# A change to a kernel

A Trainium2 kernel in raw Bass. Each change is traced through the code before it is run; then its result is given, and at the end why.

## The inputs

From the reference program:

~~~python
D_MODEL = 1024
BATCH = 1
SEQ = 512
DEPTH = 1
HG_HEADS = 8
HG_DK = 128
HG_DV = D_MODEL // HG_HEADS
HG_CHUNK = 32
NSA_HEADS = 8
NSA_GROUPS = 2
NSA_REP = NSA_HEADS // NSA_GROUPS
NSA_DK = 128
NSA_DV = 128
CMP_BLOCK = 32
CMP_STRIDE = 16
CMP_HIDDEN = 128
SLC_BLOCK = 64
SLC_TOPK = 16
WINDOW = 512
Q_BLOCK = 64
FORCE_SCORE = 1e4
REL_BUCKETS = 32
REL_MAX_DIST = 128
N_GROUPS = 4
EXP_PER_GROUP = 8
N_EXPERTS = N_GROUPS * EXP_PER_GROUP
TOPK_IN_GROUP = 2
D_EXPERT = D_MODEL // 2
MOE_BLOCK = 128
ALPHA = (2 * DEPTH) ** 0.25
BETA = (8 * DEPTH) ** -0.25
SPLITS = (HG_HEADS * HG_DK, HG_HEADS * HG_DK, HG_HEADS * HG_DV, HG_HEADS * HG_DV,
          NSA_HEADS * NSA_DK,
          NSA_GROUPS * NSA_DK, NSA_GROUPS * NSA_DV,
          NSA_GROUPS * NSA_DK, NSA_GROUPS * NSA_DV,
          NSA_GROUPS * NSA_DK, NSA_GROUPS * NSA_DV,
          3 * NSA_HEADS, D_MODEL, D_MODEL)
D_IN = sum(SPLITS)
ATTN_HEADS = 8
HEAD_DIM = 64
ATTN_WIDTH = ATTN_HEADS * HEAD_DIM
def setup_inputs(seed=0):
    out = dict(first_inputs(seed))
    for name, value in second_inputs(seed + 1).items():
        if name != "x":
            out[name + "_2"] = value
    return out
def setup_inputs(seed=0):
    import zlib
    import numpy as np
    out = dict(_drawn_inputs(seed))
    spreads = {}
    factors = {'b_in': 5.132,
     'hg_lb_logits': 3.791,
     'hg_norm_w': 4.41,
     'cmp_pos_k': 8.0,
     'cmp_w1_k': 3.522,
     'cmp_b1_k': 8.0,
     'cmp_w2_k': 3.661,
     'cmp_pos_v': 5.787,
     'cmp_b1_v': 8.0,
     'rel_bias': 2.907,
     'router_grp_b': 8.0,
     'router_exp_b': 5.01,
     'norm_mix_g_2': 8.0,
     'norm_ffn_g_2': 5.503,
     'norm_final_g_2': 2.893,
     'b_fgate_2': 8.0,
     'b_router_group_2': 8.0,
     'b_router_expert_2': 8.0}
    for name, (base, spread) in spreads.items():
        noise = np.random.default_rng([zlib.crc32(name.encode()), seed]).standard_normal(out[name].shape)
        drawn = base * np.exp(spread * noise) if base else spread * noise
        out[name] = __import__('jax').numpy.asarray(drawn.astype(out[name].dtype))
    for name, factor in factors.items():
        out[name] = (out[name] * factor).astype(out[name].dtype)
    return out
~~~

## The kernel

This version passes the check below. Parts that the changes do not touch are left out, as marked.

~~~python
from contextlib import ExitStack
import concourse.bass as bass
import numpy as np
from concourse import mybir
F32 = mybir.dt.float32
I32 = mybir.dt.int32
U32 = mybir.dt.uint32
ALU = mybir.AluOpType
ACT = mybir.ActivationFunctionType
AX = mybir.AxisListType
P = 128
SEQ = 512
D = 1024
TC = SEQ // P
KC = D // P
HEADS = 8
HG_CHUNK = 32
# ... lines 18 to 31 left out
N_EXP = N_GRP * PER_GRP
SLOTS = 64
PASSES = SEQ // SLOTS
PAIRS = N_EXP // 2
# ... lines 36 to 51 left out
def pack_consts():
# ... lines 53 to 55 left out
    ident = (p == j)
    before = (p < j)
# ... lines 58 to 64 left out
    first = np.broadcast_to(np.arange(N_EXP, 0, -1)[None, :], (P, N_EXP))
# ... lines 66 to 87 left out
    at, out = 0, {}
# ... lines 89 to 92 left out
class Kit:
# ... lines 94 to 99 left out
    def sb(self, ctx, name, shape, dt=F32):
        return ctx.enter_context(self.nc.sbuf_tensor(name, shape, dt))
# ... lines 102 to 107 left out
    def sem(self, ctx, name):
        if not any(owner is ctx for owner, _ in self.owned):
            self.owned.append((ctx, []))
            ctx.callback(self.stage_over, ctx)
        handle = self.nc.alloc_semaphore(name=name)
        next(sems for owner, sems in self.owned if owner is ctx).append(handle)
        return handle
# ... lines 115 to 132 left out
    def const(self, name, a=0, b=None):
        at, n = self.const_at[name]
        return self.consts[:, at + a:at + (n if b is None else b)]
class RestOfModulation:
# ... lines 137 to 145 left out
        self.loaded = k.dma_sems["rest_loaded"]
# ... lines 147 to 155 left out
        at, n = self.LATE[group]
# ... lines 157 to 162 left out
    def multiply(self, dve, batch):
        first = isinstance(batch, int) and batch == 0
# ... lines 165 to 177 left out
        at, n = self.LATE[group]
# ... lines 179 to 192 left out
class Opening:
    def __init__(self, k, ctx, rest, spare, area, banks, bias_banks):
        self.k, self.rest = k, rest
        own = area[:].rearrange("p (k a d) -> p k a d", a=2, d=D)
        self.wm = [spare[:].rearrange("p k s -> p (k s)")[:, j * 2 * D:(j + 1) * 2 * D].rearrange("p (a d) -> p a d", a=2)
                   for j in range(2)] + [own[:, j] for j in range(KC - 2)]
# ... lines 199 to 206 left out
        self.shift = k.sb(ctx, "ln0_shift", [P, TC])
# ... lines 208 to 212 left out
        self.c_loaded = [k.sem(ctx, f"first_c_loaded{a}") for a in range(2)]
        self.x_loaded = [k.sem(ctx, f"first_x_loaded{c}") for c in range(TC)]
# ... lines 215 to 220 stand in the diff
        self.dev_ready = k.sem(ctx, "ln0_dev_ready")
# ... lines 222 to 231 left out
        self.consts_loaded, self.rows_loaded = k.dma_sems["consts_loaded"], k.dma_sems["rows_loaded"]
        self.stored, self.spread = k.dma_sems["bias_stored"], k.dma_sems["bias_spread"]
# ... lines 234 to 240 stand in the diff
        sp.dma_start(k.cols[:], k.i["cols"]).then_inc(self.cols_loaded, 16)
# ... lines 242 to 248 stand in the diff
        both_parts(2)
        slices.send_one(sp, 2)
# ... lines 251 to 256 stand in the diff
        for w, name in ((k.w_router, "w_router"), (k.w_router_2, "w_router_2")):
            sp.dma_start(w[:], k.i[name]).then_inc(k.dma_sems["router_loaded"], 16)
    def gpsimd(self, pool):
# ... lines 260 to 264 left out
        pool.wait_ge(self.sig_ready, 1)
# ... lines 266 to 268 left out
        pool.wait_ge(self.sig_ready, 2)
        rest.load(pool, 0)
        pool.tensor_tensor(rest.acts[:, 1, :], rest.acts[:, 1, :], self.sig[:, 1, :], ALU.mult).then_inc(self.acts_ready, 1)
    def spread_bias(self, pool):
        pool.wait_ge(self.stored, 16)
        for h in range(HEADS):
            pool.dma_start(self.k.bias_spread[h], self.k.bias_rows[h:h + 1, :].broadcast_to([P, BT_ROW])).then_inc(self.spread, 16)
    def tensor(self, pe, project):
        k, ps = self.k, self.ps
        pe.wait_ge(self.onehot_loaded, 16)
# ... lines 279 to 285 stand in the diff
                last = pe.transpose(ps[kc % 4][:, c * P:(c + 1) * P], k.xn[:, c, kc * P:(kc + 1) * P], k.const("ident"))
            last.then_inc(self.turned, 1)
        for kc in range(2):
            turned(kc)
        for kc in range(KC):
# ... lines 291 to 307 left out
        for kc in range(KC):
# ... lines 309 to 313 left out
    def vector(self, dve):
# ... lines 315 to 320 left out
        for c in range(TC):
            dve.wait_ge(self.x_loaded[c], 16)
# ... lines 323 to 332 left out
        dve.scalar_tensor_tensor(out=self.shift[:], in0=mv[:, :, 0], scalar=-1.0, in1=self.rstd[:], op0=ALU.mult, op1=ALU.mult).then_inc(self.shift_ready, 1)
        dve.wait_ge(self.acts_ready, 1)
# ... lines 335 to 340 stand in the diff
            dve.tensor_tensor(k.mod_first[:, kc, :], self.raw[:, kc, :], self.b1[:, kc, :], ALU.add).then_inc(self.mod_ready, 1)
# ... lines 342 to 345 left out
class SlicesAhead:
    def __init__(self, k, ctx, tag, count, source, inside=None):
# ... lines 348 to 351 left out
        self.loaded = [k.sem(ctx, f"{tag}_loaded{n}") for n in range(count)]
        self.source = source
# ... lines 354 to 358 left out
def persistent(k, ctx):
    k.consts = k.sb(ctx, "consts", [P, k.n_consts])
    k.cols = k.sb(ctx, "cols", [P, k.n_cols])
    k.rows = k.sb(ctx, "rows", [P, k.n_rows])
    k.x = k.sb(ctx, "x", [P, TC, D])
    k.xn_at = k.here()
    k.xn = k.sb(ctx, "xn", [P, TC, D])
    k.hT_at = k.here()
    k.hT = k.sb(ctx, "hT", [P, KC, SEQ])
    k.mod_first = k.sb(ctx, "mod_first", [P, KC, 2])
# ... lines 369 to 378 left out
    k.kept_rows = [k.nc.dram_tensor(f"kept_rows{n}", [SEQ, D], F32, kind="Internal").ap() for n in range(2)]
# ... lines 380 to 383 left out
def recurrence(k, gate, squares, first_slices, rest, key_slices, proj):
# ... lines 385 to 387 left out
    with ExitStack() as ctx:
# ... lines 389 to 407 left out
        S = {n: k.sem(ctx, "hg_" + n) for n in names}
        slices = "qfgv"
        S.update({"loaded_" + a: first_slices.loaded[s] for s, a in enumerate(slices)})
        with nc.Block() as block:
# ... lines 412 to 423 left out
            def _(pe):
# ... lines 425 to 466 left out
                def scores_and_updates(n, first):
# ... lines 468 to 477 left out
                    for c in range(TC):
                        for r in range(QC):
                            rows = slice(r * HG_CHUNK, (r + 1) * HG_CHUNK)
# ... lines 481 to 567 left out
            def _(dve):
# ... lines 569 to 602 left out
                def keep_values(n, first):
# ... lines 604 to 606 left out
                    dve.tensor_tensor(v_tok, proj[1][:, :].rearrange("p (c e) -> p c e", e=P),
                                      v_bias[:, bass.ts(n, P)].unsqueeze(1).broadcast_to([P, TC, P]), ALU.add).then_inc(S["v_kept"], 1)
# ... lines 609 to 611 left out
                    dve.wait_ge(S["enb_ready"], n + 1)
                    dve.tensor_tensor(k_in[:], key, enb, ALU.mult).then_inc(S["kin_ready"], 1)
# ... lines 614 to 619 stand in the diff
                decayed(0, True)
                rest.multiply(dve, 0)
# ... lines 622 to 651 left out
class HeadNorm:
    def __init__(self, k, ctx, gate, squares):
        self.k, self.gate, self.squares = k, gate, squares
# ... lines 655 to 669 left out
    def scale(self, act, h):
# ... lines 671 to 697 left out
def key_values(k, kvT, v_tok, gates, k_cmp, v_cmp, rest, ahead, gate, squares, queries, q_projected, pair, send_tables):
# ... lines 699 to 704 left out
    with ExitStack() as ctx:
        ahead.add_compression(ctx)
        w, w_loaded = ahead.slices.w, ahead.slices.loaded
# ... lines 708 to 724 left out
        S = {n: k.sem(ctx, "kv_" + n) for n in names}
# ... lines 726 to 882 left out
        S = {n: k.sem(ctx, "at_" + n) for n in names}
# ... lines 884 to 1136 left out
    def __init__(self, src, sums, last=None):
# ... lines 1138 to 1150 left out
        w, loaded = first_slices.w, first_slices.loaded
# ... lines 1152 to 1156 left out
        source = (hidden, hidden, Halves(ohT, own[0]), Halves(onT, own[1]))
# ... lines 1158 to 1160 left out
        S = {n: k.sem(ctx, f"mg_{n}") for n in names.split()}
# ... lines 1162 to 1301 left out
KB = 1024
SLOT = 16 * KB
N_SLOTS = 9
SMALL = 2048
NOWHERE = 4096
class Map:
# ... lines 1308 to 1314 left out
    def at(self, name, offset, shape, dt=F32):
        self.count += 1
        return self.k.nc.alloc_sbuf_tensor_at(f"{name}_{self.count}", shape, dt, offset=offset)
# ... lines 1318 to 1321 left out
    def slot(self, name, s, shape):
# ... lines 1323 to 1328 left out
        self.loaded = [k.sem(ctx, f"{tag}_loaded{s}") for s in range(2)]
# ... lines 1330 to 1333 left out
    def __init__(self, k, ctx, tag, eps, mean_square=False):
# ... lines 1335 to 1342 left out
    def half(self, dve, c, h, source=None):
# ... lines 1344 to 1362 left out
class MixOut:
    def __init__(self, k, ctx, tag, memory, banks, weights, source, gate, plus, residual, affine, scale, shift, w_router, kept_rows, early):
        self.early = early
        self.k, self.weights, self.source = k, weights, source
        self.gate, self.plus, self.residual = gate, plus, residual
        self.affine, self.scale, self.shift, self.w_router = affine, scale, shift, w_router
        self.ps, self.turn_ps, self.logits_ps = banks[0:4], banks[4:6], banks[6]
        self.kept_rows = kept_rows
        at = memory.base
# ... lines 1372 to 1380 left out
        self.S = {n: k.sem(ctx, f"{tag}_{n}") for n in names.split()}
# ... lines 1382 to 1393 left out
    def tensor(self, pe):
        k, S = self.k, self.S
# ... lines 1396 to 1436 left out
        if self.affine is not None:
            self.keep_warm(pe, 4)
            logits(2)
            self.keep_warm(pe, 3)
            turned(3)
            self.keep_warm(pe, 5)
        else:
# ... lines 1444 to 1450 stand in the diff
            pe.matmul(self.ps[0][:, 0:P], ident, ident, start=True, stop=True, skip_group_check=True)
    def scalar(self, act):
        k, S = self.k, self.S
        def kept(c):
            act.wait_ge(S["turned"], c + 1)
            for kc in range(4 if self.shared(c) else KC):
                last = act.activation(k.hT[:, kc, c * P:(c + 1) * P], self.turn_ps[kc // 4][:, kc % 4 * P:(kc % 4 + 1) * P], ACT.Identity,
                                      scale=self.scale[:, kc:kc + 1], bias=self.shift[:, kc:kc + 1])
# ... lines 1459 to 1467 left out
    def vector(self, dve):
        k, S, gain = self.k, self.S, self.gain
# ... lines 1470 to 1479 left out
        for c in range(TC):
            first, last_norm = self.norms[0], self.norms[-1]
            x = k.x[:, c, :]
            for h in range(2):
                n = 2 * c + h
                cut = slice(h * 512, (h + 1) * 512)
# ... lines 1486 to 1511 left out
class Route:
    def __init__(self, k, ctx, tag, memory, logits_ps, count_ps, table_ps, logits_done, bias_row):
        self.k, self.logits_done, self.bias_row = k, logits_done, bias_row
        self.logits_ps, self.count_ps, self.table_ps = logits_ps, count_ps, table_ps
        at = memory.base + 4 * KB
# ... lines 1517 to 1529 left out
        self.chosen = tiles["chosen"][:].rearrange("p (c n) -> p c n", c=TC)
# ... lines 1531 to 1537 left out
        self.mostf = k.sb(ctx, f"{tag}_mostf", [P, 1])
        self.most = k.sb(ctx, f"{tag}_most", [P, 1], I32)
# ... lines 1540 to 1546 stand in the diff
        pe.wait_ge(S["chosen_ready"], 1)
        pe.matmul(counts[:, 0:N_EXP], k.const("before"), self.chosen[:, 0, :], start=True, stop=True, skip_group_check=True)
        for b in range(TC):
            later = counts[:, (b + 1) * N_EXP:(TC + 1) * N_EXP].rearrange("p (c n) -> p c n", n=N_EXP)
            pe.matmul(later, k.const("ones"), self.chosen[:, b, :].unsqueeze(1).broadcast_to([P, TC - b, N_EXP]), start=(b == 0), stop=False,
# ... lines 1552 to 1559 stand in the diff
            for e in range(2):
                v = self.values[:, s, 0:2, :].rearrange("p k (m e) -> p e k m", e=2)[:, e]
                last = pe.matmul(self.table_ps[e * SLOTS:(e + 1) * SLOTS, 0:2 * PAIRS].rearrange("p (k m) -> p k m", k=2),
                                 self.placed[:, s, :], v, start=(s == 0), stop=(s == 2 * TC - 1), skip_group_check=True)
        last.then_inc(self.S["rows_placed"], 1)
    def place_shares(self, pe, j):
        pe.wait_ge(self.S["shares_ready"], 1)
        for s in range(2 * TC):
            for e in range(2):
                v = self.values[:, s, 2, :].rearrange("p (m e) -> p e m", e=2)[:, e]
                last = pe.matmul(self.count_ps[e * SLOTS:(e + 1) * SLOTS, (TC + 1) * N_EXP:(TC + 1) * N_EXP + PAIRS],
                                 self.placed[:, s, :], v, start=(s == 0), stop=(s == 2 * TC - 1), skip_group_check=True)
        last.then_inc(self.S["shares_placed"], 1)
    def scalar(self, act):
        S = self.S
# ... lines 1575 to 1578 left out
    def vector(self, dve):
        k, S, small, lg, pen, el, goh = self.k, self.S, self.small, self.lg, self.pen, self.el, self.goh
# ... lines 1581 to 1589 left out
            dve.tensor_tensor(out, out, k.const("first", 0, n).unsqueeze(1).broadcast_to([P, TC, n]), ALU.mult)
# ... lines 1591 to 1600 left out
        dve.tensor_tensor(self.ge[:], lg[:, :, 0:N_GRP], per_token(small["gtop"], N_GRP), ALU.subtract).then_inc(S["shifted"], 1)
# ... lines 1602 to 1610 left out
        dve.tensor_tensor(self.chosen, oh[0], oh[1], ALU.add).then_inc(S["chosen_ready"], 1)
        dve.tensor_tensor(small["d"][:], small["m2"][:], small["m1"][:], ALU.subtract).then_inc(S["shifted"], 1)
        for kind, name in ((0, "token"), (1, "target")):
# ... lines 1614 to 1619 stand in the diff
        dve.tensor_reduce(self.earlier[:], self.el2, AX.X, ALU.add)
        dve.drain()
        self.slots(dve, 0)
        self.rows(dve, 0)
        dve.tensor_scalar(self.first_rows[:].rearrange("p k m -> p (k m)"), self.table_ps[:, 0:2 * PAIRS], float(NOWHERE), None, ALU.add).then_inc(self.S["first_rows_ready"], 1)
        dve.tensor_reduce(self.mostf[:], self.count_ps[:, TC * N_EXP:(TC + 1) * N_EXP], AX.X, ALU.max)
        dve.drain()
        dve.tensor_copy(self.most[:], self.mostf[:]).then_inc(S["most_ready"], 1)
        share, d = self.share, small["d"]
        dve.wait_ge(S["risen"], 2)
# ... lines 1630 to 1633 left out
        dve.reciprocal(share[:, 0:TC], small["gsum"][:])
        dve.drain()
# ... lines 1636 to 1642 stand in the diff
    def rows(self, dve, j):
        dve.wait_ge(self.S["rows_placed"], j + 1)
        dve.tensor_scalar(self.slot_rows[:].rearrange("p k m -> p (k m)"), self.table_ps[:, 0:2 * PAIRS], float(NOWHERE), None, ALU.add).then_inc(self.S["rows_ready"], 1)
    def shares(self, dve, j):
        dve.wait_ge(self.S["shares_placed"], j + 1)
        dve.tensor_copy(self.slot_share[:], self.count_ps[:, (TC + 1) * N_EXP:(TC + 1) * N_EXP + PAIRS]).then_inc(self.S["share_ready"], 1)
# ... lines 1649 to 1656 left out
class Experts:
    def __init__(self, k, ctx, tag, nth, memory, banks, route, F, up_parts, down, source, stored, scale, shift, gate, plus, residual):
        self.residual = residual
        self.k, self.F, self.FC, self.NU, self.route = k, F, F // P, len(up_parts), route
        self.up_v, self.down_v = up_parts, down
        self.source, self.stored, self.scale, self.shift, self.gate, self.plus = source, stored, scale, shift, gate, plus
        self.results = k.results[nth]
        self.kept_pairs = 1
        work = k.hT_at
        self.hg = [memory.at(f"{tag}_hg{b}", work + 4 * b * KB, [P, KC, P]) for b in range(2)]
        self.sig = memory.at(f"{tag}_sig", work + 8 * KB, [P, F])
# ... lines 1668 to 1680 stand in the diff
        self.res_stored = [k.dma_sems[f"{tag}_res_stored{b}"] for b in range(2)]
        def up(m, u):
# ... lines 1683 to 1695 left out
        self.at = {s: i for i, s in enumerate(self.slices)}
# ... lines 1697 to 1700 left out
        self.last_loaded = [k.sem(ctx, f"{tag}_last_loaded{f}") for f in range(self.FC)]
    def done_early(self, m):
        return self.NU == 1 and m == PAIRS - 2
    def slice(self, i):
        what, m, u, h = self.slices[i]
        s = i % N_SLOTS
        return (self.up_w[s], self.up_v[u][m, h]) if what == "up" else (self.down_w[s], self.down_v[m, h])
    def load_pieces(self, sp):
        for q in range(KC // 2):
# ... lines 1710 to 1713 left out
            place, source = self.slice(N_SLOTS + q // 2)
            n = place.shape[2] // 2
            cut = slice(q % 2 * n, (q % 2 + 1) * n)
# ... lines 1717 to 1721 left out
    def load(self, sp, i, j):
        what, m, u, e = self.slices[i]
        if i >= N_SLOTS or not isinstance(j, int):
            before, n, part, _ = self.slices[i - N_SLOTS if i >= N_SLOTS else self.final_slice(i)]
# ... lines 1726 to 1728 left out
        if i >= self.last_slot:
            if i == len(self.slices) - 1:
                for f in range(self.FC):
                    sp.dma_start(self.last_w[:, :, f, :], self.down_v[m, f // 2][:, :, f % 2, :]).then_inc(self.last_loaded[f], 16)
# ... lines 1733 to 1738 stand in the diff
    def over_passes(self, eng, of_pass, more=None, done=None):
        of_pass(0)
        with eng.If(self.busiest(eng) > SLOTS):
# ... lines 1742 to 1779 left out
    def gpsimd(self, pool, added):
        S, route = self.S, self.route
        rows = route.slot_rows
# ... lines 1783 to 1787 left out
        def gather(j, m):
            b = m % 2
            if m >= 2:
                pool.wait_ge(S["x_turned"], j * PAIRS + (m - 1))
# ... lines 1792 to 1798 stand in the diff
            begin(j)
            pool.indirect_dma_start(self.results, bass.IndirectOffsetOnAxis(ap=rows[:, 1, m:m + 1], axis=0), self.res[m % 2][:], None,
                                    bounds_check=2 * SEQ - 1, oob_is_err=False).then_inc(self.res_stored[m % 2], 16)
# ... lines 1802 to 1808 stand in the diff
                    gather(j, m)
# ... lines 1810 to 1815 left out
            if isinstance(j, int):
                pool.drain().then_inc(S["early_stored"], 1)
        def more():
            for sem in added.loaded:
# ... lines 1820 to 1822 left out
        def done():
# ... lines 1824 to 1829 stand in the diff
            i = self.at[slice]
            if isinstance(j, int) and N_SLOTS <= i < N_SLOTS + 2:
                pe.wait_ge(self.pieces_loaded[i - N_SLOTS], 32)
            else:
# ... lines 1834 to 1860 stand in the diff
                    last = pe.matmul(self.up_ps[u][e * SLOTS:(e + 1) * SLOTS, :], self.hg[m % 2][:, kc, e * SLOTS:(e + 1) * SLOTS],
                                     w[:, e, kc % 4, :], start=(kc == 0), stop=(kc == KC - 1))
                if isinstance(j, int) and m == 0 and u == 0 and kc % 2 and kc < KC - 1:
                    last.then_inc(S["first_read"], 1)
# ... lines 1865 to 1867 left out
        def turn_mid(j, m):
            pe.wait_ge(S["mid_ready"], j * PAIRS + (m + 1))
            if isinstance(j, int) and m == 0:
                pe.wait_ge(self.route.S["first_rows_ready"], 1)
# ... lines 1872 to 1874 left out
        def down(j, m):
# ... lines 1876 to 1880 left out
            for f in range(FC):
                if m == PAIRS - 1:
                    pe.wait_ge(self.last_loaded[f], j * 16 + 16)
# ... lines 1884 to 1888 left out
                for side in range(2):
                    for e in range(2):
                        last = pe.matmul(self.res_ps[side][e * SLOTS:(e + 1) * SLOTS, :], self.midT[:, f, e * SLOTS:(e + 1) * SLOTS],
                                         w[:, e, side * 512:(side + 1) * 512], start=(f == 0), stop=(f == FC - 1))
            last.then_inc(S["down_done"], 1)
        def of_pass(j):
# ... lines 1895 to 1905 stand in the diff
                if isinstance(j, int) and m == PAIRS - 1 and self.NU == 1:
# ... lines 1907 to 1912 stand in the diff
                    turn_rows(j, m + 1)
# ... lines 1914 to 1928 left out
        self.then_sums(pe, of_pass, lambda one_pass: added.products(pe, one_pass))
# ... lines 1930 to 1941 stand in the diff
        def of_pass(j):
            modulated(j, 0)
            if isinstance(j, int) and self.residual != 1.0:
                for c in range(TC):
                    act.activation(self.k.x[:, c, :], self.k.x[:, c, :], ACT.Copy, scale=float(self.residual)).then_inc(S["x_scaled"], 1)
            if self.NU == 1:
                modulated(j, 1)
            for m in range(PAIRS):
                act.wait_ge(S["up_done0"], j * PAIRS + (m + 1))
                if m:
                    act.wait_ge(S["mid_ready"], j * PAIRS + m)
# ... lines 1953 to 1958 left out
    def vector(self, dve, added):
        S, F, FC = self.S, self.F, self.FC
        def gated(j, m):
            dve.wait_ge(S["sig_ready"], j * PAIRS + (m + 1))
            dve.tensor_tensor(self.sig[:], self.sig[:], self.up_ps[0][:, 0:F], ALU.mult).then_inc(S["up_read"], 1)
# ... lines 1964 to 1971 left out
            dve.tensor_tensor(self.mid[:], self.sig[:], other, ALU.mult).then_inc(S["mid_ready"], 1)
        def keep_mid(j, m):
# ... lines 1974 to 1976 left out
            elif not isinstance(j, int):
                dve.wait_ge(S["down_done"], j * PAIRS)
            dve.tensor_copy(self.midT[:].rearrange("p f s -> p (f s)"), self.mid_ps[:, 0:FC * P]).then_inc(S["midT_ready"], 1)
        def weighted(j, m):
            dve.wait_ge(S["down_done"], j * PAIRS + (m + 1))
# ... lines 1982 to 1985 left out
            for side in range(2):
                cut = slice(side * 512, (side + 1) * 512)
                last = dve.scalar_tensor_tensor(out=self.res[m % 2][:, cut], in0=self.res_ps[side][:, :], scalar=self.route.slot_share[:, m:m + 1],
                                                in1=self.gain[:, cut], op0=ALU.mult, op1=ALU.mult)
# ... lines 1990 to 2000 stand in the diff
                dve.drain()
            else:
                self.route.next_pass(dve, j, self.res_stored)
            for m in range(PAIRS):
                if isinstance(j, int) and m == PAIRS - 2:
                    added.place(dve, self.route.first_rows[:, 0, PAIRS - self.kept_pairs:PAIRS])
                if m and not self.done_early(m - 1):
                    keep_mid(j, m - 1)
                gated(j, m)
# ... lines 2010 to 2015 stand in the diff
                    keep_mid(j, m)
# ... lines 2017 to 2031 left out
class AddOut:
    def __init__(self, k, ctx, tag, memory, banks, experts, residual, affine, scale=None, shift=None, store=None, following=None):
        self.k, self.experts, self.residual, self.affine, self.following = k, experts, residual, affine, following
        self.scale, self.shift, self.store, self.ps = scale, shift, store, banks
        self.y_place, self.rows_place = (0, 6) if store is None else (3, 5)
        y, rows = (memory.ring + place * SLOT for place in (self.y_place, self.rows_place))
        self.y = [memory.at(f"{tag}_y{c}", y + 8 * c * KB, [P, 2, D]) for c in range(TC)]
        self.rows = [memory.at(f"{tag}_row{n}", rows if n else experts.route.over, [P, D]) for n in range(2 if store is None else 1)]
# ... lines 2040 to 2048 left out
        self.loaded = [k.sem(ctx, f"{tag}_loaded{c}") for c in range(TC)]
        self.rows_loaded = [k.sem(ctx, f"{tag}_row_loaded{n}") for n in range(len(self.rows))]
        self.tokens_loaded = k.sem(ctx, f"{tag}_tokens_loaded")
        names = "eps_set summed later_summed added read x_ready square_ready dev_ready rstd_ready scaled turned0 turned1 kept stored"
        self.S = {n: k.sem(ctx, f"{tag}_{n}") for n in names.split()}
    def load_tokens(self, sp):
# ... lines 2055 to 2061 stand in the diff
        for c in range(TC):
            if emptied is not None and c % 2 == 0:
                emptied(sp, self.y_place + c // 2)
            sp.dma_start(self.y[c][:], view[c]).then_inc(self.loaded[c], 16)
# ... lines 2066 to 2070 left out
    def used(self, sp):
        for sem in self.loaded:
# ... lines 2073 to 2082 left out
        for sem in self.loaded:
# ... lines 2084 to 2101 left out
    def sync(self, sp, send_next):
        k, S = self.k, self.S
# ... lines 2104 to 2106 left out
        if self.store is not None:
# ... lines 2108 to 2110 left out
            for h in range(2):
                cut = slice(h * 512, (h + 1) * 512)
# ... lines 2113 to 2117 left out
    def add(self, pe, c, stationary, moving, start=False, stop=False, halves=(0, 1)):
# ... lines 2119 to 2139 left out
    def products(self, pe, one_pass):
        k, S, res = self.k, self.S, self.experts.res
        last_ready = self.experts.S["last_ready"]
        ident = k.const("ident")
        def add(c, stationary, moving, start=False, stop=False):
# ... lines 2145 to 2147 left out
        def rows(c, n, **flags):
# ... lines 2149 to 2167 left out
    def tensor(self, pe):
        k, S = self.k, self.S
        ident = k.const("ident")
# ... lines 2171 to 2192 left out
        k, S = self.k, self.S
# ... lines 2194 to 2219 left out
    def vector(self, dve):
        k, S = self.k, self.S
# ... lines 2222 to 2230 left out
        def total(c):
            dve.wait_ge(S["added"], c + 1)
            for h in range(2):
                cut = slice(h * 512, (h + 1) * 512)
# ... lines 2235 to 2257 left out
        for c in range(TC):
# ... lines 2259 to 2266 left out
            for h in range(2):
                cut = slice(h * 512, (h + 1) * 512)
# ... lines 2269 to 2278 left out
def half_end(k, tag, nth, memory, weights, source, mix, affine, router, F, up_parts, down, ffn, add, send_next, begun):
    nc = k.nc
    with ExitStack() as ctx:
        bank = begun + k.banks(ctx, f"{tag}_ps", 8 - len(begun))
        gate, plus, residual = mix
        scale, shift, ffn_gate, ffn_plus = ffn
# ... lines 2285 to 2287 left out
        route = Route(k, ctx, f"{tag}_route", memory, bank[6], bank[7], bank[4], out.S["logits_done"], bias_row)
        experts = Experts(k, ctx, tag, nth, memory, bank, route, F, up_parts, down, k.kept_rows[nth], out.stored, scale, shift,
# ... lines 2290 to 2292 left out
        with nc.Block() as block:
# ... lines 2294 to 2306 left out
            def _(pool):
                pool.memset(added.eps[:], 1e-6).then_inc(added.S["eps_set"], 1)
                experts.gpsimd(pool, added)
# ... lines 2310 to 2315 stand in the diff
            @block.scalar
            def _(act):
                out.scalar(act)
                route.scalar(act)
                experts.scalar(act)
# ... lines 2321 to 2339 left out
        at = memory.mixed + SLOT
        self.wv = memory.at("p2_wv", at, [P, KC, 512 + QUARTER])
        self.w = [memory.at(f"p2_w{s}", at + (20 + 4 * s) * KB, [P, KC, P])[:] for s in range(2)]
        self.loaded = [k.sem(ctx, f"p2_loaded{s}") for s in range(2)]
# ... lines 2344 to 2347 left out
        for kc in range(first, end):
# ... lines 2349 to 2365 left out
def project_second(k, qk, v_tok, u, w_pool, diff, catT, first_slices, psv):
# ... lines 2367 to 2369 left out
    with ExitStack() as ctx:
        wv, wv_loaded = first_slices.wv, first_slices.wv_loaded
        tiles = [first_slices.w, [k.xn[:, half, :].rearrange("p (k j) -> p k j", j=P) for half in range(2)]]
        loaded = [first_slices.loaded, [k.sem(ctx, f"p2_loaded{half}b") for half in range(2)]]
# ... lines 2374 to 2385 left out
        S = {n: k.sem(ctx, "p2_" + n) for n in names}
# ... lines 2387 to 2591 left out
        S = {n: k.sem(ctx, "fa_" + n) for n in names}
# ... lines 2593 to 2693 left out
        memory = Map(k)
# ... lines 2695 to 2734 left out
    at = dict(hq=0, hf=1024, hv=2048, hg=3072, nq=4096, kc=5120, vc=5376, ks=5632, vs=5888, kw=6144, vw=6400,
              gate=6656, mgh=6680, mgn=7704)
# ... lines 2737 to 2739 left out
        n, rows, m = w.shape
        return w.reshape(n, rows // P, P, m).transpose(0, 2, 1, 3)
    def by_half(w, n_halves):
        n, rows, m = w.shape
# ... lines 2744 to 2748 left out
    mod_first = np.stack([mod_w[1], mod_w[0]], 2)
# ... lines 2750 to 2762 left out
        consts=np.concatenate([a for _, a in pack_consts()], 1),
        cols=np.concatenate([_columns(vectors[n]) for n, _ in pack_columns()], 1),
        rows=np.concatenate([f(v).reshape(-1) for n, _ in pack_rows() for v in short[n]]),
# ... lines 2766 to 2799 left out
~~~

## The check

Each version is built for the chip and then run in the instruction-level simulator with its race detector on. The run must end, and the outputs must be finite and agree with the reference within bounds. A version can fail by a data race, a semaphore race, a deadlock, NaN or inf, wrong values, a read of memory that it has not written, or a refusal by the build. The simulator fills memory that was never written with NaN and refuses most reads of bytes that still belong to an earlier tile.

## Change 1, to the kernel above

~~~diff
--- before.py
+++ after.py
@@ -215,6 +215,7 @@
         self.w_loaded = [k.sem(ctx, f"first_w_loaded{kc}") for kc in range(KC)]
         self.cols_loaded = k.sem(ctx, "first_cols_loaded")
         self.onehot_loaded, self.rel_loaded = k.dma_sems["onehot_loaded"], k.dma_sems["rel_loaded"]
+        self.ident_loaded = k.sem(ctx, "first_ident_loaded")
         self.sig_ready = k.sem(ctx, "first_sig_ready")
         self.acts_ready = k.sem(ctx, "first_acts_ready")
         self.var_ready = k.sem(ctx, "ln0_var_ready")
@@ -234,7 +235,8 @@
     def sync(self, sp, slices):
         k, rest = self.k, self.rest
         def both_parts(kc):
-            sp.dma_start(self.wm[kc], k.i["mod_first"][kc]).then_inc(self.w_loaded[kc], 16)
+            for cut in (slice(0, 2),) if kc < KC - 1 else (slice(0, 1), slice(1, 2)):
+                sp.dma_start(self.wm[kc][:, cut, :], k.i["mod_first"][kc][:, cut, :]).then_inc(self.w_loaded[kc], 16)
         def condition(a):
             sp.dma_start(rest.acts[:, a, :], k.i["c_rows"][a * D:(a + 1) * D].partition_broadcast(P)).then_inc(self.c_loaded[a], 16)
         condition(0)
@@ -242,7 +244,7 @@
         for c in range(TC):
             sp.dma_start(k.x[:, c, :], k.i["x"][c * P:(c + 1) * P, :]).then_inc(self.x_loaded[c], 16)
         both_parts(0)
-        sp.dma_start(k.consts[:], k.i["consts"]).then_inc(self.consts_loaded, 16)
+        sp.dma_start(k.const("ident"), k.i["consts"][:, 0:P]).then_inc(self.ident_loaded, 16)
         both_parts(1)
         slices.send_one(sp, 0)
         slices.send_one(sp, 1)
@@ -251,6 +253,7 @@
         for kc in range(3, KC):
             both_parts(kc)
         slices.send_one(sp, 3)
+        sp.dma_start(k.consts[:, P:], k.i["consts"][:, P:]).then_inc(self.consts_loaded, 16)
         condition(1)
         sp.dma_start(k.rows[:], k.i["rows"].partition_broadcast(P)).then_inc(self.rows_loaded, 16)
         sp.dma_start(k.value_bias[:], k.i["value_bias"].partition_broadcast(P)).then_inc(self.rows_loaded, 16)
@@ -279,7 +282,7 @@
         pe.wait_ge(self.rel_loaded, 16)
         for j in range(2):
             pe.matmul(self.bias_ps[j][0:HEADS, :], self.rel[:], self.onehot[:, j * 512:(j + 1) * 512], start=True, stop=True).then_inc(self.bias_made, 1)
-        pe.wait_ge(self.consts_loaded, 16)
+        pe.wait_ge(self.ident_loaded, 16)
         pe.wait_ge(self.scaled, TC)
         def turned(kc):
             for c in range(TC):
@@ -335,6 +338,8 @@
         for kc in range(KC):
             dve.wait_ge(self.w_loaded[kc], 16)
             for part in range(2):
+                if part and kc == KC - 1:
+                    dve.wait_ge(self.w_loaded[kc], 32)
                 dve.tensor_tensor_reduce(self.wm[kc][:, part, :], self.wm[kc][:, part, :], rest.acts[:, 0, :], 1.0, 0.0, ALU.mult, ALU.add,
                                          self.raw[:, kc, part:part + 1])
             dve.drain()
@@ -614,6 +619,7 @@
                 dve.tensor_scalar(one_lb[:], lb[:], -1.0, 1.0, ALU.mult, ALU.add)
                 dve.drain()
                 dve.wait_ge(k.dma_sems["rows_loaded"], 32)
+                dve.wait_ge(k.dma_sems["consts_loaded"], 16)
                 forget(0, True)
                 running(0)
                 keep_values(0, True)
@@ -1444,7 +1450,7 @@
             turned(3)
             logits(2)
         logits(3)
-        self.keep_warm(pe, 22)
+        self.keep_warm(pe, 14)
     def keep_warm(self, pe, n):
         ident = self.k.const("ident")
         for _ in range(n):
@@ -1540,7 +1546,9 @@
         self.slot_rows = k.sb(ctx, f"{tag}_slot_rows", [P, 2, PAIRS], U32)
         self.slot_share = k.sb(ctx, f"{tag}_slot_share", [P, PAIRS])
         self.first_rows = k.sb(ctx, f"{tag}_first_rows", [P, 2, PAIRS])
-        names = "shifted risen chosen_ready counted most_ready placed_ready shares_ready rows_placed shares_placed rows_ready first_rows_ready share_ready"
+        self.place0 = k.sb(ctx, f"{tag}_place0", [P, TC, 2])
+        self.first_onehot = memory.at(f"{tag}_first_onehot", k.hT_at + 14 * KB, [P, TC, 2, SLOTS])
+        names = "shifted risen first_placed chosen_ready counted most_ready placed_ready shares_ready rows_placed shares_placed rows_ready first_rows_ready share_ready"
         self.S = {n: k.sem(ctx, f"{tag}_{n}") for n in names.split()}
     def tensor(self, pe):
         k, S, counts = self.k, self.S, self.count_ps
@@ -1552,8 +1560,6 @@
                       skip_group_check=True)
         pe.matmul(counts[:, N_EXP:TC * N_EXP], k.const("before"), self.chosen[:, 1:TC, :].rearrange("p c n -> p (c n)"), start=False, stop=True,
                   skip_group_check=True).then_inc(S["counted"], 1)
-        self.place_rows(pe, 0)
-        self.place_shares(pe, 0)
     def place_rows(self, pe, j):
         pe.wait_ge(self.S["placed_ready"], j + 1)
         for s in range(2 * TC):
@@ -1614,6 +1620,13 @@
             dve.tensor_tensor(self.values[:, :, kind, :], self.ohs, k.const(name).unsqueeze(2).broadcast_to([P, 2 * TC, N_EXP]), ALU.mult)
         dve.wait_ge(S["counted"], 1)
         counts = self.count_ps[:, 0:TC * N_EXP].rearrange("p (c n) -> p c n", n=N_EXP)
+        dve.scalar_tensor_tensor(out=self.place0[:], in0=self.chosen[:, :, 0:2], scalar=-float(SEQ), in1=counts[:, :, 0:2], op0=ALU.mult, op1=ALU.add)
+        dve.drain()
+        slot = k.const("slot").unsqueeze(1).broadcast_to([P, 2, SLOTS])
+        for c in range(TC):
+            last = dve.scalar_tensor_tensor(out=self.first_onehot[:, c, :, :], in0=slot, scalar=-float(SEQ),
+                                            in1=self.place0[:, c, :].unsqueeze(2).broadcast_to([P, 2, SLOTS]), op0=ALU.add, op1=ALU.is_equal)
+        last.then_inc(S["first_placed"], 1)
         for s in range(2):
             dve.tensor_tensor(self.el2[:, s * TC:(s + 1) * TC, :], oh[s], counts, ALU.mult)
         dve.drain()
@@ -1636,7 +1649,6 @@
         dve.tensor_tensor(share[:, TC:2 * TC], share[:, 0:TC], d[:], ALU.mult)
         dve.drain()
         dve.tensor_tensor(self.values[:, :, 2, :], self.ohs, share[:].unsqueeze(2).broadcast_to([P, 2 * TC, N_EXP]), ALU.mult).then_inc(S["shares_ready"], 1)
-        self.shares(dve, 0)
     def slots(self, dve, j):
         dve.tensor_tensor(self.placed, self.earlier[:].unsqueeze(2).broadcast_to([P, 2 * TC, SLOTS]),
                           self.k.const("slot").unsqueeze(1).broadcast_to([P, 2 * TC, SLOTS]), ALU.is_equal).then_inc(self.S["placed_ready"], 1)
@@ -1668,13 +1680,14 @@
         self.mid = memory.at(f"{tag}_mid", work + 8 * KB + 4 * F, [P, F])
         self.midT = memory.at(f"{tag}_midT", work + 8 * KB + 8 * F, [P, self.FC, P])
         self.xg = [memory.at(f"{tag}_xg{b}", k.xn_at + 4 * b * KB, [P, D]) for b in range(2)]
+        self.second_xg = memory.at(f"{tag}_second_xg", work + 4 * KB, [P, D])
         self.res = [memory.at(f"{tag}_res{b}", k.xn_at + (8 + 4 * b) * KB, [P, D]) for b in range(2)]
         self.gain = memory.at(f"{tag}_gain", memory.base, [P, D])
         self.x_ps, self.up_ps, self.mid_ps, self.res_ps = banks[0:2], banks[2:4], banks[4], banks[5:7]
         self.up_w = [memory.slot(f"{tag}_up{s}", s, [P, 2, KC // 2, 512]) for s in range(N_SLOTS)]
         self.down_w = [memory.slot(f"{tag}_down{s}", s, [P, 2, 2, D]) for s in range(N_SLOTS)]
         self.loaded = [k.sem(ctx, f"{tag}_loaded{s}") for s in range(N_SLOTS)]
-        names = ("gain_turned x_turned first_hg_ready x_scaled hg_ready first_read up_done0 up_done1 sig_ready up_read mid_ready mid_turned midT_ready down_done res_ready early_stored all_stored last_ready")
+        names = ("gain_turned x_turned first_turned first_hg_ready x_scaled hg_ready first_read up_done0 up_done1 sig_ready up_read mid_ready mid_turned midT_ready down_done res_ready early_stored all_stored last_ready")
         self.S = {n: k.sem(ctx, f"{tag}_{n}") for n in names.split()}
         self.spare = k.sb(ctx, f"{tag}_spare", [P, 1])
         self.x_loaded = [k.dma_sems[f"{tag}_x_loaded{b}"] for b in range(2)]
@@ -1733,6 +1746,8 @@
         else:
             place, source = self.slice(i)
             sp.dma_start(place[:], source).then_inc(self.loaded[s], 16)
+    def rows_of(self, j, m):
+        return self.second_xg if isinstance(j, int) and m == 1 else self.xg[m % 2]
     def busiest(self, eng):
         eng.wait_ge(self.route.S["most_ready"], 1)
         return eng.value_load(self.route.most[0:1, 0:1], min_val=0, max_val=SEQ)
@@ -1792,7 +1807,7 @@
             elif not isinstance(j, int):
                 pool.wait_ge(S["x_turned"], j * PAIRS)
             begin(j)
-            pool.indirect_dma_start(self.xg[b][:], None, self.source, bass.IndirectOffsetOnAxis(ap=rows[:, 0, m:m + 1], axis=0),
+            pool.indirect_dma_start(self.rows_of(j, m)[:], None, self.source, bass.IndirectOffsetOnAxis(ap=rows[:, 0, m:m + 1], axis=0),
                                     bounds_check=SEQ - 1, oob_is_err=False).then_inc(self.x_loaded[b], 16)
         def scatter(j, m):
             pool.wait_ge(S["res_ready"], j * PAIRS + (m + 1))
@@ -1802,7 +1817,7 @@
         def of_pass(j):
             pool.wait_ge(route.S["rows_ready"], j + 1)
             begin(j)
-            for m in range(2):
+            for m in range(1 if isinstance(j, int) else 0, 2):
                 gather(j, m)
             for m in range(2, PAIRS + 4):
                 if m < PAIRS:
@@ -1824,6 +1839,11 @@
             pool.drain().then_inc(S["all_stored"], 1)
         pool.wait_ge(self.stored, 16 * TC)
         self.then_sums(pool, of_pass, lambda one_pass: added.later_sums(pool, one_pass), more, done)
+    def turn_gain(self, pe):
+        pe.wait_ge(self.route.S["shifted"], 1)
+        for n in range(KC):
+            last = pe.transpose(self.res_ps[n // 4][:, n % 4 * P:(n % 4 + 1) * P], self.gate[:, n:n + 1].broadcast_to([P, P]), self.k.const("ident"))
+        last.then_inc(self.S["gain_turned"], 1)
     def tensor(self, pe, added):
         k, S, FC = self.k, self.S, self.FC
         def ready(j, *slice):
@@ -1834,27 +1854,38 @@
                 pe.wait_ge(self.loaded[i % N_SLOTS], self.times(i, j))
             return i % N_SLOTS
         def turn_rows(j, m):
-            pe.wait_ge(self.x_loaded[m % 2], j * 16 * (PAIRS // 2) + 16 * (m // 2 + 1))
+            pe.wait_ge(self.x_loaded[m % 2], j * 16 * (PAIRS // 2) + 16 * (m // 2 + m % 2))
             if m:
                 pe.wait_ge(S["hg_ready"], j * PAIRS + m)
-                if isinstance(j, int) and m == 1:
-                    pe.wait_ge(S["first_hg_ready"], 1)
             elif not isinstance(j, int):
                 pe.wait_ge(S["hg_ready"], j * PAIRS)
             for kc in range(KC):
-                last = pe.transpose(self.x_ps[kc // 4][:, kc % 4 * P:(kc % 4 + 1) * P], self.xg[m % 2][:, kc * P:(kc + 1) * P], k.const("ident"))
+                last = pe.transpose(self.x_ps[kc // 4][:, kc % 4 * P:(kc % 4 + 1) * P], self.rows_of(j, m)[:, kc * P:(kc + 1) * P], k.const("ident"))
+            last.then_inc(S["x_turned"], 1)
+        def first_rows():
+            pe.wait_ge(self.route.S["first_placed"], 1)
+            for kc in range(KC):
+                for c in range(TC):
+                    last = pe.matmul(self.x_ps[kc // 4][:, kc % 4 * P:(kc % 4 + 1) * P], k.xn[:, c, kc * P:(kc + 1) * P],
+                                     self.route.first_onehot[:, c].rearrange("p e s -> p (e s)"), start=(c == 0), stop=(c == TC - 1), skip_group_check=True)
+                if kc == KC // 2 - 1:
+                    last.then_inc(S["first_turned"], 1)
+                    self.route.place_rows(pe, 0)
             last.then_inc(S["x_turned"], 1)
         def up(j, m, u, within=None):
             if u == 0:
-                pe.wait_ge(S["hg_ready"], j * PAIRS + (m + 1))
                 if isinstance(j, int) and m == 0:
                     pe.wait_ge(S["first_hg_ready"], 1)
+                else:
+                    pe.wait_ge(S["hg_ready"], j * PAIRS + (m + 1))
                 before = S["up_read"] if self.NU == 2 else S["mid_ready"]
                 if m:
                     pe.wait_ge(before, j * PAIRS + m)
                 elif not isinstance(j, int):
                     pe.wait_ge(before, j * PAIRS)
             for kc in range(KC):
+                if isinstance(j, int) and m == 0 and u == 0 and kc == KC // 2:
+                    pe.wait_ge(S["hg_ready"], 1)
                 if kc % 4 == 0:
                     w = self.up_w[ready(j, "up", m, u, kc // 4)]
                 for e in range(2):
@@ -1895,11 +1926,9 @@
             if not isinstance(j, int):
                 self.route.place_rows(pe, j)
                 self.route.place_shares(pe, j)
-            turn_rows(j, 0)
-            if isinstance(j, int):
-                for n in range(KC):
-                    last = pe.transpose(self.res_ps[n // 4][:, n % 4 * P:(n % 4 + 1) * P], self.gate[:, n:n + 1].broadcast_to([P, P]), k.const("ident"))
-                last.then_inc(S["gain_turned"], 1)
+                turn_rows(j, 0)
+            else:
+                first_rows()
             for m in range(PAIRS):
                 early = m == 0 and self.NU == 1
                 within = (lambda: turn_rows(j, 1)) if early else None
@@ -1907,6 +1936,8 @@
                     added.tokens(pe, 0)
                     within = lambda: added.tokens(pe, 1)
                 up(j, m, 0, within)
+                if isinstance(j, int) and m == 0:
+                    self.route.place_shares(pe, 0)
                 if m and not self.done_early(m - 1):
                     turn_mid(j, m - 1)
                 if m + 1 < PAIRS and not early:
@@ -1930,12 +1961,19 @@
     def scalar(self, act):
         S, F, last_up = self.S, self.F, self.S[f"up_done{self.NU - 1}"]
         def modulated(j, m):
-            act.wait_ge(S["x_turned"], j * PAIRS + (m + 1))
+            first = isinstance(j, int) and m == 0
+            if first:
+                act.wait_ge(S["first_turned"], 1)
+            else:
+                act.wait_ge(S["x_turned"], j * PAIRS + (m + 1))
             if m >= 2:
                 act.wait_ge(last_up, j * PAIRS + (m - 1))
             elif not isinstance(j, int):
                 act.wait_ge(last_up, j * PAIRS)
-            for kc in range(4 if isinstance(j, int) and m == 0 else KC):
+            for kc in range(KC):
+                if first and kc == KC // 2:
+                    last.then_inc(S["first_hg_ready"], 1)
+                    act.wait_ge(S["x_turned"], 1)
                 last = act.activation(self.hg[m % 2][:, kc, :], self.x_ps[kc // 4][:, kc % 4 * P:(kc % 4 + 1) * P], ACT.Identity,
                                       scale=self.scale[:, kc:kc + 1], bias=self.shift[:, kc:kc + 1])
             last.then_inc(S["hg_ready"], 1)
@@ -1990,11 +2028,6 @@
             last.then_inc(S["res_ready"], 1)
         def of_pass(j):
             if isinstance(j, int):
-                dve.wait_ge(S["x_turned"], 1)
-                for kc in range(4, KC):
-                    last = dve.tensor_scalar(self.hg[0][:, kc, :], self.x_ps[1][:, (kc - 4) * P:(kc - 3) * P],
-                                             self.scale[:, kc:kc + 1], self.shift[:, kc:kc + 1], ALU.mult, ALU.add)
-                last.then_inc(S["first_hg_ready"], 1)
                 dve.wait_ge(S["gain_turned"], 1)
                 for h in range(2):
                     dve.tensor_scalar(self.gain[:, h * 512:(h + 1) * 512], self.res_ps[h][:, :], float(self.plus), None, ALU.add)
@@ -2010,6 +2043,8 @@
                 if m and self.NU == 2:
                     weighted(j, m - 1)
                 finished(j, m)
+                if isinstance(j, int) and m == 0:
+                    self.route.shares(dve, 0)
                 if m and self.NU == 1 and not self.done_early(m - 1):
                     weighted(j, m - 1)
                 if self.done_early(m):
@@ -2055,7 +2090,7 @@
         sp.dma_start(self.onehot[-1][:], self.k.i["tokens"].partition_broadcast(P)).then_inc(self.tokens_loaded, 16)
     def load_row(self, sp, n):
         if n == 0:
-            sp.wait_ge(self.experts.route.S["share_ready"], 1)
+            sp.wait_ge(self.experts.route.S["shares_ready"], 1)
         sp.dma_start(self.rows[n][:], self.k.i["norm_rows"][self.affine + n:self.affine + n + 1, :].broadcast_to([P, D])).then_inc(self.rows_loaded[n], 16)
     def load(self, sp, emptied=None):
         view = self.experts.results.rearrange("(s c p) d -> c p s d", s=2, p=P)
@@ -2310,6 +2345,7 @@
             @block.tensor
             def _(pe):
                 out.tensor(pe)
+                experts.turn_gain(pe)
                 route.tensor(pe)
                 experts.tensor(pe, added)
                 added.tensor(pe)
~~~

### Trace

1. The diff, in order.
   - Opening: new `ident_loaded`. The weights `wm[7]` load as two DMAs on `w_loaded[7]`. `consts` is split at column 128, with its tail sent later. PE waits for `ident_loaded`. DVE waits for 32 before part 1 of kc 7.
   - Recurrence: DVE waits for `consts_loaded`.
   - MixOut: `keep_warm` goes from 22 to 14.
   - Route: `place0`, `first_onehot` at hT+14 KB, semaphore `first_placed`. The two place calls and `shares` move out.
   - Experts: `second_xg` at work+4 KB, `first_turned`, `rows_of`, no gather for m=0 in pass 0, `turn_gain` moved forward, `first_rows` on PE, and new modulation waits. The DVE share of the first modulation is removed and `shares` moved.
   - AddOut: `load_row(0)` waits for `shares_ready`.

2. Does the split of `wm[7]` keep its waits sound? For kc = 0 and 3, `cut` is `slice(0, 2)`: one DMA, +16, and DVE waits for 16. For kc = 7 the loop issues part 0 and then part 1, each with `.then_inc(self.w_loaded[kc], 16)`. SP has no wait between them, so both are in flight. The final count is 32. DVE runs `dve.wait_ge(self.w_loaded[kc], 16)`, reads `wm[7][:, 0, :]`, and then waits for 32 before part 1.

   The wait for 32 needs both complete increments and is sound. The wait for 16 can be met by part 0's sixteen, by part 1's sixteen, or by a mixture such as 10 from part 0 and 6 from part 1. The Trainium skill's page on DMA says that completion is not FIFO per issuing engine, and that two in-flight DMAs on one semaphore can pass an intermediate wait before the first has fully landed. Nothing else on DVE's path waits for part 0. The DVE instruction also writes `wm[7][:, 0, :]` in place, so it may touch bytes that DMA is still writing. The suspicion stands.

3. Is the constant split otherwise covered? PE's first transposes read `ident` after `ident_loaded` reaches 16, one DMA. The source slice is columns 0:128. The order inside `pack_consts` is partly left out, though `ident` appears first. DVE in the recurrence waits for 16 on `consts_loaded`, again one DMA. Other engines' first uses of the tail lie in left-out lines.

4. Does `first_onehot` select the right tokens? `place0 = -512*chosen + count`. The one-hot compares `slot - 512` with it. Chosen with count 5 gives -507, which matches slot 5. Not chosen gives 0 or more, while `slot - 512` is at most -449 for slots 0 to 63, so no match. Shapes: [P,4,2] and [P,2,64], all in SBUF except `counts`, the only PSUM tensor input. `drain` stands between producer and reader. PE waits for `first_placed`. The arithmetic closes.

5. Do the new placements collide? With F=512, `hg` takes 0–8 KB, `sig` 8–10, `mid` 10–12, `midT` 12–14 and `first_onehot` 14–16. The second half's F is not printed. The old hT readers, the logits matmuls, precede `counted`, which precedes the one-hot write. `second_xg` covers `hg[1]`: the gather for m=1 lands there, PE transposes it, `x_turned` becomes 2, and ACT writes `hg[1]` only after `x_turned >= 2`. Closed by that wait.

6. Can xn be overwritten under `first_rows`? The m=2 gather to `xg[0]` waits for `x_turned >= 1`, which `first_rows` gives on its last matmul. The m=3 gather waits for 2. Both follow every xn read.

7. Do the load counts still agree? Pass 0: m=1 waits for `x_loaded[1]` 16; m=2 for `x_loaded[0]` 16*(1+0)=16, its first gather; m=3 for 32. Even loads in pass 0 total 7*16=112. Pass 1, m=0 adds 16, making 128, and the formula gives 128; m=2 gives 144. The counts agree.

8. Do PSUM banks clash? In `first_rows`, kc 0–3 fill bank 0 and raise `first_turned`. ACT reads bank 0 while PE fills bank 4 by `place_rows` and then bank 1. ACT waits for `x_turned` before kc 4. Each group of four chunks finishes before the next starts in its bank, so clearing bits does no harm. `turn_gain` writes banks 5 and 6 after `shifted` reaches 1. DVE's copy of the logits out of bank 6 lies in left-out lines, before that increment in program order as far as the names show.

9. Can the moved shares deadlock? PE runs `up(0,0)` on `first_hg_ready` and `hg_ready`, both from ACT, then `place_shares` waits for `shares_ready`, raised in `route.vector`. DVE calls `shares(0)` after `finished(0,0)`. For two up parts, PE issues `place_shares` before u=1, so DVE's wait does not block it. `weighted(0)` follows `shares(0)` on DVE. No cycle appears.

10. Does `load_row(0)` overwrite values that PE still reads? It writes `route.over`, whose offset is left out. Later passes repeat `place_rows` and `place_shares` from `placed` and `values`, so a norm row kept there until AddOut could not cover them in a correct kernel. The moved wait shows no printed fault.

11. Weighing: the printed semaphore counts and placements of Route and Experts hold. Step 2 is met first, in the opening, and exists on every run as a wait for 16 that two unordered sets of increments can satisfy. The memory race on part 0 follows from it, but the wait itself is the fault. The forecast is a semaphore race on `first_w_loaded7`; the remaining chance is that the detector takes the two DMAs of one queue as ordered.

Verdict before the run: it fails with a semaphore race (chance of passing: 23 in 100).

### Result

The version failed with a semaphore race.

~~~text
SemaphoreRace: DVE (I-771) waits for semaphore $149 first_w_loaded7 >= 16, which can be met by SP (I-73) (incremented it to 16) and also by SP (I-74) (incremented it to 32): on hardware the wait may pass after either.
~~~

## Trying a fix

Step 2 of the trace found this fault. I-73 and I-74 are SP's two loads of `wm[7]`, both counted on `first_w_loaded7`; either set of sixteen can meet DVE's wait I-771 for 16. Each half needs a semaphore of its own.

~~~diff
--- before.py
+++ after.py
@@ -217,4 +217,5 @@
         self.onehot_loaded, self.rel_loaded = k.dma_sems["onehot_loaded"], k.dma_sems["rel_loaded"]
         self.ident_loaded = k.sem(ctx, "first_ident_loaded")
+        self.half_loaded = k.sem(ctx, "first_w_half_loaded")
         self.sig_ready = k.sem(ctx, "first_sig_ready")
         self.acts_ready = k.sem(ctx, "first_acts_ready")
@@ -237,5 +238,6 @@
         def both_parts(kc):
             for cut in (slice(0, 2),) if kc < KC - 1 else (slice(0, 1), slice(1, 2)):
-                sp.dma_start(self.wm[kc][:, cut, :], k.i["mod_first"][kc][:, cut, :]).then_inc(self.w_loaded[kc], 16)
+                loaded = self.half_loaded if cut.start else self.w_loaded[kc]
+                sp.dma_start(self.wm[kc][:, cut, :], k.i["mod_first"][kc][:, cut, :]).then_inc(loaded, 16)
         def condition(a):
             sp.dma_start(rest.acts[:, a, :], k.i["c_rows"][a * D:(a + 1) * D].partition_broadcast(P)).then_inc(self.c_loaded[a], 16)
@@ -340,5 +342,5 @@
             for part in range(2):
                 if part and kc == KC - 1:
-                    dve.wait_ge(self.w_loaded[kc], 32)
+                    dve.wait_ge(self.half_loaded, 16)
                 dve.tensor_tensor_reduce(self.wm[kc][:, part, :], self.wm[kc][:, part, :], rest.acts[:, 0, :], 1.0, 0.0, ALU.mult, ALU.add,
                                          self.raw[:, kc, part:part + 1])
~~~

Only the load of part 0 now raises `first_w_loaded7`, and only that of part 1 raises `first_w_half_loaded`, so each wait for 16 counts one whole DMA. The patch adds one semaphore to a limited number. The larger risk is a fault that the first message hid: a left-out early reader of the tail of `consts`, or the second half's placement of `first_onehot`. The printed counts elsewhere agree, so a pass is more likely than not. Chance of passing: 72 in 100.

The patched version passed the check.

The run confirms that one semaphore for each half of `wm[7]` closes the race. The patch cures the fault: both loads stay in flight, and DVE can still start on part 0 alone. It costs one semaphore and adds no wait. A semaphore for each half is one cure, not the only one as the try has it: a single wait for 32 before part 0 would also be sound, but DVE could then not start on part 0 alone. No left-out early reader of the tail of `consts` and no clash of `first_onehot` showed. The printed code shows no other place to mend; the patched version was not run on a chip.

## Why change 1 failed

For a wait for at least a count of DMA increments, an increment that it did not count must be ordered after the wait or after the increments that it counted. The second load was ordered after neither. The Trainium skill's DMA page gives the ground: completion is not FIFO per issuing engine. Before the change one DMA loaded both parts for kc 7, so the wait for 16 had a single source.

A chip would be exposed too: that page reports stale partitions from such sharing on trn2. This kernel on a chip: not run.

The trace in hindsight. The forecast before the run was right, and step 2 decided it. The counts of step 7 hold: "Even loads in pass 0 total 7*16=112" needs `PAIRS` to be 16, and it is, as `N_EXP // 2` with 32 experts. Steps 3, 8 and 10 rested partly on left-out lines, and step 5 left the second half's F open. The patched version keeps the Route and Experts changes, and it passed, so the points left open in steps 3, 5, 8 and 10 showed no fault in the simulator.

To carry over. When one DMA is split into two so that the consumer can start on the first part, check that each part has its own semaphore, or that the second load is ordered after the wait for the first or after the first load's increments. Without that order, an intermediate wait on a shared semaphore does not say which part has landed.
